# A change to a kernel

A Trainium2 kernel in Tile for eight cores. Each change is traced through the code before it is run; then its result is given, and at the end why.

## The inputs

From the reference program:

~~~python
D_MODEL = 2048
BATCH = 1
SEQ = 256
DEPTH = 1
HEAD_DIM = 128
DIFF_HEADS = D_MODEL // 512
DIFF_V_DIM = 2 * HEAD_DIM
FOX_HEADS = D_MODEL // 256
Q_BLOCK = 128
ROPE_THETA = 10000.0
N_GROUPS = 4
EXPERTS_PER_GROUP = 8
N_EXPERTS = N_GROUPS * EXPERTS_PER_GROUP
TOP_K = 2
EXPERT_FF = D_MODEL // 4
MOE_BLOCK = 128
LN_EPS = 1e-5
DEEPNORM_ALPHA = (2 * DEPTH) ** 0.25
DEEPNORM_BETA = (8 * DEPTH) ** -0.25
DIFF_QK_COLS = DIFF_HEADS * 2 * HEAD_DIM
DIFF_V_COLS = DIFF_HEADS * DIFF_V_DIM
FOX_QK_COLS = FOX_HEADS * HEAD_DIM
FOX_V_COLS = FOX_HEADS * HEAD_DIM
GATE_COLS = 2 * D_MODEL
IN_SIZES = (DIFF_QK_COLS, DIFF_QK_COLS, DIFF_V_COLS, FOX_QK_COLS, FOX_QK_COLS, FOX_V_COLS, FOX_HEADS, GATE_COLS)
IN_COLS = sum(IN_SIZES)
IN_SPLITS = tuple(np.cumsum(IN_SIZES)[:-1].tolist())
VALUE_SEGMENTS = (2, 5)
kernel_name = "hybrid_diffattn_fox_hmoe_deepnorm"
~~~

The reference program's inputs, by name, type and shape, before any split over the cores:

~~~text
x: bfloat16 [1, 256, 2048]
w_in: bfloat16 [1, 2048, 10248]
b_forget: bfloat16 [1, 8]
lam_q1: bfloat16 [1, 128]
lam_k1: bfloat16 [1, 128]
lam_q2: bfloat16 [1, 128]
lam_k2: bfloat16 [1, 128]
diff_norm_g: bfloat16 [1, 4, 256]
w_proj_diff: bfloat16 [1, 1024, 2048]
w_proj_fox: bfloat16 [1, 1024, 2048]
w_out: bfloat16 [1, 2048, 2048]
ln1_g: bfloat16 [1, 2048]
ln1_b: bfloat16 [1, 2048]
w_router_group: bfloat16 [1, 2048, 4]
b_router_group: bfloat16 [1, 4]
w_router_expert: bfloat16 [1, 4, 2048, 8]
b_router_expert: bfloat16 [1, 4, 8]
w_gate: bfloat16 [1, 32, 2048, 512]
w_up: bfloat16 [1, 32, 2048, 512]
w_down: bfloat16 [1, 32, 512, 2048]
ln2_g: bfloat16 [1, 2048]
ln2_b: bfloat16 [1, 2048]
~~~

## The kernel

This version passes the check below.

~~~python
import math
import numpy as np
import ml_dtypes
from concourse import mybir, bass
from concourse.libnrt import PhysicalAddress
from concourse.replica_groups import get_dma_mask_from_physical
BF = mybir.dt.bfloat16
F32 = mybir.dt.float32
FP = mybir.dt.float16
U32 = mybir.dt.uint32
AX = ("core_a", "core_b", "hbm")
AF = mybir.ActivationFunctionType
OP = mybir.AluOpType
XL = mybir.AxisListType
ALL = [list(range(8))]
ALPHA = 2.0 ** 0.25
LAM_INIT = 0.8 - 0.6 * math.exp(0.0)
EPS = 1e-5
SCALE = 128 ** -0.5
CAP = 64
def input_shard_spec():
    return {
        "w_gate": (None, AX, None, None),
        "w_up": (None, AX, None, None),
        "w_down": (None, AX, None, None),
        "w_proj_diff": (None, None, AX),
        "w_proj_fox": (None, None, AX),
        "w_out": (None, AX, None),
    }
def _tables():
    bf = ml_dtypes.bfloat16
    inv = 10000.0 ** (-np.arange(0, 128, 2, dtype=np.float32) / 128.0)
    ang = np.arange(256, dtype=np.float32)[:, None] * inv[None, :]
    cos = np.concatenate([np.cos(ang), np.cos(ang)], 1).T
    sin = np.concatenate([np.sin(ang), np.sin(ang)], 1).T
    rope = np.zeros((2, 128, 2, 256), np.float32)
    rope[0, :, 0], rope[0, :, 1] = cos, sin
    rope[1, :, 0], rope[1, :, 1] = 1.0, 0.0
    i = np.arange(128)
    ident = np.eye(128, dtype=np.float32)
    rot = np.zeros((128, 128), np.float32)
    for m in range(64):
        rot[m + 64, m] = -1.0
        rot[m, m + 64] = 1.0
    strict = (i[:, None] < i[None, :]).astype(np.float32)
    z = np.zeros((128, 240), np.float32)
    for r in range(8):
        for p in range(16):
            z[r * 16 + p, 112 + p] = 1.0
    s16 = np.zeros((128, 4, 128), np.float32)
    for k in range(4):
        for r in range(128):
            s16[k * 4 + (r // 16) % 4, k, r] = 1.0
    same = ((i[:, None] // 64 == i[None, :] // 64) & (i[:, None] % 16 == i[None, :] % 16)) * 0.25
    iota = np.broadcast_to(np.arange(1, 65, dtype=np.float32)[None], (128, 64))
    iota8 = np.broadcast_to(np.arange(8, dtype=np.float32)[None], (128, 8))
    ch = np.concatenate([ident, rot, strict, same, z, iota, iota8], 1).astype(np.float16)
    s16 = s16[0:16].reshape(16, 512).astype(bf)
    return rope, ch, s16
def kernel(tc, ins, outs):
    nc = tc.nc
    V, S, G, PE, SP = nc.vector, nc.scalar, nc.gpsimd, nc.tensor, nc.sync
    rope_np, ch_np, s16_np = _tables()
    rope_d = nc.inline_tensor(rope_np, name="rope_tab")
    ch_d = nc.inline_tensor(ch_np, name="ch_tab")
    s16_d = nc.inline_tensor(s16_np, name="s16_tab")
    md_np = np.zeros((2, 128, 4), np.float32)
    md_np[0, :, 0] = 1.0
    md_np[1, :, 1] = 1.0
    md_d = nc.inline_tensor(md_np, name="md_tab")
    from contextlib import ExitStack
    es2 = ExitStack()
    with ExitStack() as es:
        es.enter_context(tc.manual_schedule(engines={
            mybir.EngineType.PE, mybir.EngineType.DVE, mybir.EngineType.Activation, mybir.EngineType.SP, mybir.EngineType.Pool}))
        cst = es.enter_context(tc.sbuf_pool(name="cst", bufs=1))
        wp = es.enter_context(tc.sbuf_pool(name="wp", bufs=1))
        big = es.enter_context(tc.sbuf_pool(name="big", bufs=1))
        ps = es.enter_context(tc.psum_pool(name="ps", bufs=8))
        NW = 16
        S_preload = nc.scalar.preload_act_table_set
        DEPTH = 4
        issued = []
        smalls = []
        def spdma(out, in_, throttle=True):
            d = SP.dma_start(out=out, in_=in_)
            if throttle:
                if len(issued) >= DEPTH:
                    tc.add_manual_dep(d.ins, issued[-DEPTH].ins.name,
                                      mybir.DependencyInfo(mybir.DependencyClass.Sync, mybir.DependencyReason.DATA),
                                      reason="bounded prefetch queue")
                issued.append(d)
                if smalls:
                    o, i_ = smalls.pop(0)
                    SP.dma_start(out=o, in_=i_)
            return d
        def W(shape, name, dt=BF):
            return wp.tile(shape, dt, name=name, tag="w", bufs=NW)
        def C(shape, dt, name):
            return cst.tile(shape, dt, name=name)
        def T(shape, dt, name):
            return cst.tile(shape, dt, name=name, tag="t2k", bufs=8)
        def P(shape, dt=F32, name="pb"):
            t = ps.tile([128, 512], F32, name=name, tag="b", bufs=8)
            ap = t[:] if dt == F32 else t[:].bitcast(dt)
            return ap
        x = ins["x"][0]
        w_in = ins["w_in"][0].rearrange("(j p) c -> p j c", p=128)
        nc.scalar.preload_act_table_set("natural_log_exp_and_others")
        ch = C([128, 512 + 312], FP, "ch")
        S.dma_start(out=ch[:], in_=ch_d[:])
        identh, rotm, strict, same_h = (ch[:, k * 128:(k + 1) * 128] for k in range(4))
        selz = ch[:, 512:752]
        identb = C([128, 128], BF, "identb")
        V.tensor_copy(identb[:], identh)
        ident = identb[:]
        x_sb = W([128, 2, 2048], "x_sb")
        for hh in range(2):
            for b in range(2):
                spdma(x_sb[:, b, hh * 1024:(hh + 1) * 1024], x[b * 128:(b + 1) * 128, hh * 1024:(hh + 1) * 1024])
        pid = SP.partition_id()
        pida = S.partition_id()
        wf = C([128, 16, 2], BF, "wf")
        S.dma_start(out=wf[:], in_=w_in[:, :, bass.ds((pida % 4) * 2 + 6144, 2)])
        rope = big.tile([128, 2, 256], F32, name="rope", tag="C", bufs=1)
        S.dma_start(out=rope[:], in_=rope_d[bass.ds(pida // 4, 1)].rearrange("o p a t -> p (o a) t"))
        s16t = C([16, 512], BF, "s16t")
        S.dma_start(out=s16t[:], in_=s16_d[:])
        s16 = s16t[:].rearrange("p (k r) -> p k r", k=4)
        def Cap(shape, dt, name):
            return C(shape, dt, name)[:]
        mask, ones_b, ones_h = Cap([128, 128], BF, "mask"), Cap([128, 128], BF, "ones_b"), Cap([128, 128], FP, "ones_h")
        tri2, same4, nsame4 = Cap([128, 256], F32, "tri2"), Cap([128, 128], F32, "same4"), Cap([128, 128], F32, "nsame4")
        ident_f, epsc = Cap([128, 128], F32, "ident_f"), Cap([128, 4], F32, "epsc")
        iota_f = Cap([128, 72], F32, "iota_f")
        ones_f, iota1, iota8 = tri2[:, 128:256], iota_f[:, 0:64], iota_f[:, 64:72]
        def derive_tables():
            V.memset(ones_b, 1.0)
            V.memset(ones_h, 1.0)
            V.memset(tri2[:, 128:256], 1.0)
            V.memset(epsc, 0.0)
            V.memset(epsc[:, 1:2], EPS)
            V.tensor_scalar(mask, strict, -1e30, None, OP.mult)
            V.tensor_tensor(tri2[:, 0:128], strict, identh, OP.add)
            V.tensor_copy(same4, same_h)
            V.tensor_scalar(nsame4, same_h, -1.0, None, OP.mult)
            V.tensor_copy(ident_f, identh)
            V.tensor_copy(iota_f, ch[:, 752:824])
        base = pid * 256 + (pid // 4) * 2048
        wsec = {}
        def wload(nm, off, bb):
            t = W([128, 16, 256], "w" + nm)
            for hh in range(4):
                spdma(t[:, hh * 4:(hh + 1) * 4, :], w_in[:, hh * 4:(hh + 1) * 4, bass.ds(bb + off, 256)])
            wsec[nm] = t
        md = C([128, 4], F32, "md")
        bfg = C([128, 2], BF, "bfg")
        lamv = T([1, 4, 128], BF, "lamv")
        dng = C([128, 2], BF, "dng")
        xown = C([128, 512], BF, "xown")
        lnp = C([16, 512], BF, "lnp")
        wrr = C([128, 16, 4], BF, "wrr")
        wre = C([128, 4, 16, 8], BF, "wre")
        br = C([1, 40], BF, "br")
        V.memset(br[:, 4:8], -3e38)
        sm_ = smalls.append
        sm_((md[:], md_d[bass.ds(pid // 4, 1)].rearrange("o p a -> p (o a)")))
        sm_((bfg[:], ins["b_forget"][:, bass.ds((pid % 4) * 2, 2)].to_broadcast([128, 2])))
        for k, nm in enumerate(("lam_q1", "lam_k1", "lam_q2", "lam_k2")):
            sm_((lamv[:, k, :], ins[nm][:, :]))
        sm_((dng[:], ins["diff_norm_g"][0][bass.ds(pid % 4, 1)].rearrange("o (e p) -> p (o e)", p=128)))
        sm_((wrr[:], ins["w_router_group"][0].rearrange("(p j) g -> p j g", j=16)))
        for g in range(4):
            sm_((wre[:, g], ins["w_router_expert"][0, g].rearrange("(p j) e -> p j e", j=16)))
        for k, nm in enumerate(("ln1_g", "ln1_b", "ln2_g", "ln2_b")):
            sm_((lnp[k * 4:(k + 1) * 4, :], ins[nm].rearrange("o (q f) -> (o q) f", q=4)))
        for b in range(2):
            sm_((xown[b * 64:(b + 1) * 64, :], x[bass.ds(pid * 16 + b * 128, 16), :].rearrange("p (q f) -> q p f", q=4)))
        sm_((br[:, 0:4], ins["b_router_group"][:, :]))
        sm_((br[:, 8:40], ins["b_router_expert"][:, :, :].rearrange("o g e -> o (g e)")))
        gbase = pid * 256
        wload("k", 1024, base)
        wload("q", 0, base)
        wload("v", 2048, base)
        wload("g0", 6152, gbase)
        wload("g1", 8200, gbase)
        wg2 = [wsec["g0"], wsec["g1"]]
        wpj = W([128, 2, 8, 256], "wpj")
        for k, nm in enumerate(("w_proj_diff", "w_proj_fox")):
            for hh in range(2):
                spdma(wpj[:, k, hh * 4:hh * 4 + 4], ins[nm][0].rearrange("(j p) c -> p j c", p=128)[:, hh * 4:hh * 4 + 4, :])
        wout = W([128, 2, 2048], "wout")
        for hh in range(2):
            for k in range(2):
                spdma(wout[:, k, hh * 1024:(hh + 1) * 1024],
                      ins["w_out"][0, k * 128:(k + 1) * 128, hh * 1024:(hh + 1) * 1024])
        xT = W([128, 16, 256], "xT")
        for jj in range(4):
            tp = P(None, BF, "tp").rearrange("p (j t) -> p j t", j=4)
            for j4 in range(4):
                for b in range(2):
                    j = jj * 4 + j4
                    PE.transpose(tp[:, j4, b * 128:(b + 1) * 128], x_sb[:, b, j * 128:(j + 1) * 128], ident)
            (V.tensor_copy if jj % 2 == 0 else S.copy)(xT[:, jj * 4:(jj + 1) * 4, :], tp)
        derive_tables()
        qk = {}
        pqs = {}
        def proj_qk(nm):
            pq = P(None, F32, "pq").rearrange("p (h t) -> p h t", h=2)
            for h in range(2):
                for j in range(16):
                    PE.matmul(pq[:, h, :], wsec[nm][:, j, h * 128:(h + 1) * 128], xT[:, j, :],
                              start=j == 0, stop=j == 15)
            raw = T([128, 2, 256], FP, "raw" + nm)
            S.copy(raw[:], pq)
            t1 = T([128, 2, 256], F32, "t1" + nm)
            V.tensor_tensor(t1[:], pq, rope[:, 0:1, :].to_broadcast([128, 2, 256]), OP.mult)
            pqs[nm] = (raw, t1)
        def rope_qk(nm):
            raw, t1 = pqs[nm]
            pr = P(None, F32, "pr").rearrange("p (h t) -> p h t", h=2)
            PE.matmul(pr, rotm, raw[:], start=True, stop=True)
            t2 = T([128, 2, 256], F32, "t2" + nm)
            V.tensor_tensor(t2[:], pr, rope[:, 1:2, :].to_broadcast([128, 2, 256]), OP.mult)
            r = C([128, 2, 256], FP, "r" + nm)
            V.tensor_tensor(r[:], t1[:], t2[:], OP.add)
            qk[nm] = r
        proj_qk("k")
        pf = P(None, F32, "pf")
        for b in range(2):
            for j in range(16):
                PE.matmul(pf[:, b * 2:b * 2 + 2], xT[:, j, b * 128:(b + 1) * 128], wf[:, j, :],
                          start=j == 0, stop=j == 15)
        rope_qk("k")
        z = C([128, 4], F32, "zf")
        V.tensor_tensor(z[:].rearrange("p (b h) -> p b h", b=2), pf[:, 0:4].rearrange("p (b h) -> p b h", b=2),
                        bfg[:].unsqueeze(1).to_broadcast([128, 2, 2]), OP.add)
        za = C([128, 4], F32, "za")
        S.activation(za[:], z[:], AF.Abs)
        S.activation(za[:], za[:], AF.Exp, scale=-1.0)
        S.activation(za[:], za[:], AF.Ln, bias=1.0)
        nl = C([128, 4], F32, "nl")
        V.scalar_tensor_tensor(nl[:], z[:], 0.0, za[:], OP.min, OP.subtract)
        V.tensor_scalar(nl[:], nl[:], -1.0 / SCALE, md[:, 1:2], OP.mult, OP.mult)
        nlb = T([128, 4, 128], F32, "nlb")
        V.tensor_copy(nlb[:], nl[:].unsqueeze(2).to_broadcast([128, 4, 128]))
        proj_qk("q")
        lp = T([1, 2, 128], F32, "lp")
        ls = C([1, 8], F32, "ls")
        V.tensor_tensor(lp[:, 0, :], lamv[:, 0, :], lamv[:, 1, :], OP.mult)
        V.tensor_tensor(lp[:, 1, :], lamv[:, 2, :], lamv[:, 3, :], OP.mult)
        V.tensor_reduce(ls[:, 0:2], lp[:], XL.X, OP.add)
        S.activation(ls[:, 2:4], ls[:, 0:2], AF.Exp)
        V.tensor_tensor(ls[:, 4:5], ls[:, 3:4], ls[:, 2:3], OP.subtract)
        V.tensor_scalar(ls[:, 4:5], ls[:, 4:5], -LAM_INIT, None, OP.add)
        pv = P(None, F32, "pv").rearrange("p (b e) -> p b e", b=2)
        v_sb = C([128, 2, 256], FP, "v_sb")
        for b in range(2):
            for j in range(16):
                PE.matmul(pv[:, b, :], xT[:, j, b * 128:(b + 1) * 128], wsec["v"][:, j, :],
                          start=j == 0, stop=j == 15)
            if b == 0:
                rope_qk("q")
        plm = P(None, F32, "plm")
        PE.matmul(plm[:, 0:1], ones_f[0:1, :], ls[:, 4:5], start=True, stop=True)
        sc = C([128, 8], F32, "sc")
        V.tensor_copy(sc[:, 0:1], plm[:, 0:1])
        V.tensor_tensor(sc[:, 1:2], sc[:, 0:1], md[:, 0:1], OP.mult)
        V.tensor_tensor(sc[:, 2:3], sc[:, 1:2], md[:, 1:2], OP.add)
        gm = C([128, 2], F32, "gm")
        V.tensor_scalar(gm[:], dng[:], 1.0 - LAM_INIT, md[:, 0:1], OP.mult, OP.mult)
        V.tensor_scalar(gm[:], gm[:], md[:, 1:2], None, OP.add)
        mdh = C([128, 1], F32, "mdh")
        V.tensor_scalar(mdh[:], md[:, 0:1], -0.5, None, OP.mult)
        S.copy(v_sb[:], pv)
        pgs = {}
        def gate(k, c):
            if c == 0:
                pgs[k] = P(None, F32, "pg").rearrange("p (c t) -> p c t", c=2)
            for j in range(16):
                PE.matmul(pgs[k][:, c, :], wg2[k][:, j, c * 128:(c + 1) * 128], xT[:, j, :], start=j == 0, stop=j == 15)
        AT = [C([128, 2, 256], FP, f"AT{m}") for m in range(2)]
        sps = {}
        for i in range(2):
            n = 128 * (i + 1)
            for h in range(2):
                sp_ = P(None, F32, "sp")
                PE.matmul(sp_[:, 0:n], qk["q"][:, h, i * 128:(i + 1) * 128], qk["k"][:, h, 0:n], start=True, stop=False)
                PE.matmul(sp_[:, 0:n], nlb[:, h, :], tri2[:, 0:n], start=False, stop=False)
                if i == 1:
                    PE.matmul(sp_[:, 128:256], nlb[:, 2 + h, :], tri2[:, 0:128], start=False, stop=False)
                PE.matmul(sp_[:, n - 128:n], ident, mask, start=False, stop=True)
                sps[i, h] = sp_
        gate(0, 0)
        aa, prob, rs = {}, {}, {}
        mxs = {}
        for i in range(2):
            n = 128 * (i + 1)
            for h in range(2):
                sp_ = sps[i, h]
                mx = C([128, 2], F32, f"mx{i}{h}")
                mxs[i, h] = mx
                V.tensor_reduce(mx[:, 0:1], sp_[:, 0:n], XL.X, OP.max)
                V.tensor_scalar(mx[:, 0:1], mx[:, 0:1], -SCALE, None, OP.mult)
                pr_ = big.tile([128, n], F32, name=f"prob{i}{h}", tag="Y", bufs=4)
                S.activation(pr_[:], sp_[:, 0:n], AF.Exp, bias=mx[:, 0:1], scale=SCALE, accum_out=mx[:, 1:2])
                prob[i, h] = pr_
        for i in range(2):
            n = 128 * (i + 1)
            for h in range(2):
                ri = C([128, 1], F32, f"ri{i}{h}")
                V.reciprocal(ri[:], mxs[i, h][:, 1:2])
                rs[i, h] = ri
            cc_ = C([128, 3], F32, f"cc{i}")
            V.tensor_tensor(cc_[:, 0:1], rs[i, 1][:], sc[:, 1:2], OP.mult)
            V.tensor_tensor(cc_[:, 1:2], rs[i, 1][:], sc[:, 2:3], OP.mult)
            V.tensor_tensor(cc_[:, 2:3], rs[i, 0][:], md[:, 0:1], OP.mult)
            for m in range(2):
                tmp = T([128, n], F32, f"tmp{i}{m}")
                S.mul(tmp[:], prob[i, 1][:], cc_[:, m:m + 1])
                a = T([128, n], FP, f"a{i}{m}")
                V.scalar_tensor_tensor(a[:], prob[i, 0][:], rs[i, 0][:] if m == 0 else cc_[:, 2:3], tmp[:], OP.mult, OP.add)
                aa[i, m] = a
        gate(0, 1)
        for i in range(2):
            n = 128 * (i + 1)
            for m in range(2):
                tpa = P(None, FP, "tpa")
                for kt in range(i + 1):
                    PE.transpose(tpa[:, kt * 128:(kt + 1) * 128], aa[i, m][:, kt * 128:(kt + 1) * 128], identh)
                (S.copy if m == 0 else V.tensor_copy)(AT[m][:, 0:i + 1, i * 128:(i + 1) * 128],
                                                      tpa[:, 0:n].rearrange("p (k q) -> p k q", q=128))
        po = P(None, F32, "po").rearrange("p (e q) -> p e q", e=2)
        for m in range(2):
            PE.matmul(po[:, m, :], v_sb[:, 0, m * 128:(m + 1) * 128], AT[m][:, 0, :], start=True, stop=False)
            PE.matmul(po[:, m, 128:256], v_sb[:, 1, m * 128:(m + 1) * 128], AT[m][:, 1, 128:256], start=False, stop=True)
        sq = T([128, 2, 256], BF, "sq")
        S.activation(sq[:], po, AF.Square)
        wrc = T([128, 16, 40], BF, "wrc")
        V.memset(wrc[:, :, 4:8], 0.0)
        V.tensor_copy(wrc[:, :, 0:4], wrr[:])
        V.tensor_copy(wrc[:, :, 8:40].rearrange("p j (g e) -> p j g e", g=4), wre[:].rearrange("p g j e -> p j g e"))
        pws = []
        for hh in range(2):
            pw = P(None, BF, "pw").rearrange("p (j r) -> p j r", j=8)
            for j in range(8):
                PE.transpose(pw[0:40, j, :], wrc[:, hh * 8 + j, :], ident)
            pws.append(pw)
        pss = P(None, F32, "pss")
        for m in range(2):
            PE.matmul(pss[:, 0:256], ones_b, sq[:, m, :], start=m == 0, stop=m == 1)
        rr = T([128, 256], F32, "rr")
        epst = C([128, 1], F32, "epst")
        V.memset(epst[:], EPS)
        S.activation(rr[:], pss[:, 0:256], AF.Ln, bias=epst[:], scale=1.0 / 256)
        S.activation(rr[:], rr[:], AF.Exp, scale=mdh[:])
        gate(1, 0)
        gate(1, 1)
        oT = C([128, 2, 256], FP, "oT")
        for m in range(2):
            V.scalar_tensor_tensor(oT[:, m, :], po[:, m, :], gm[:, m:m + 1], rr[:], OP.mult, OP.mult)
        oA = big.tile([128, 8, 512], FP, name="oA", tag="A", bufs=1)
        rcv = big.tile([128, 2, 2048], FP, name="rcv", tag="C", bufs=1)
        cc1 = es2.enter_context(tc.collective(replica_groups=ALL, shared_outs=[oA[:], rcv[:]], sems=3))
        inc1 = cc1.remote_dma_broadcast_einops(oA[:], oT[:].rearrange("p e t -> p (e t)"), remote_sem=cc1.sems[0], repeat="R p f -> S p R f")
        cc1.wait_inc(cc1.sems[0], inc1, acquire=[oA[:]])
        wrT = W([40, 128, 16], "wrT")
        S_preload("silu_and_others")
        sg = [T([128, 2, 256], F32, f"sg{k}") for k in range(2)]
        S.activation(sg[0][:], pgs[0], AF.Tanh, scale=0.5)
        S.activation(sg[1][:], pgs[1], AF.Tanh, scale=0.5)
        S_preload("exp_and_others")
        for hh in range(2):
            V.tensor_copy(wrT[:, :, hh * 8:(hh + 1) * 8], pws[hh][0:40].rearrange("p j r -> p r j"))
        pw2 = P(None, BF, "pw2")[:, 0:640].rearrange("p (j c) -> p j c", j=16)
        wrTf = wrT[:].rearrange("c p j -> c (p j)")
        gb = C([128, 4, 512], BF, "gb")
        pgb = [P(None, F32, "pgb") for k in range(2)]
        for k in range(2):
            PE.matmul(pgb[k], s16[:, k, :], lnp[:], start=True, stop=True)
        for j in range(16):
            PE.transpose(pw2[:, j, :], wrTf[:, j * 128:(j + 1) * 128], ident[0:40, 0:40])
        for k in range(2):
            V.tensor_scalar(sg[k][:], sg[k][:], 0.5, 0.5, OP.mult, OP.add)
        S.copy(gb[:, 0, :], pgb[0])
        S.copy(gb[:, 1, :], pgb[1])
        wr = C([128, 16, 40], BF, "wr")
        V.tensor_copy(wr[:], pw2)
        pgb = [P(None, F32, "pgb") for k in range(2)]
        for k in range(2):
            PE.matmul(pgb[k], s16[:, 2 + k, :], lnp[:], start=True, stop=True)
            S.copy(gb[:, 2 + k, :], pgb[k])
        def pe_fill(n):
            pd = P(None, F32, "pd")
            for k in range(n):
                PE.matmul(pd, ident, xT[:, 0:2, :].rearrange("p a b -> p (a b)"), start=True, stop=True)
        mT = T([128, 2, 256], FP, "mT")
        pus = [P(None, F32, "pu").rearrange("p (c t) -> p c t", c=2) for k in range(2)]
        for c in range(2):
            for k in range(2):
                for j in range(8):
                    r, e = k * 4 + j // 2, j % 2
                    PE.matmul(pus[k][:, c, :], wpj[:, k, j, c * 128:(c + 1) * 128], oA[:, r, e * 256:(e + 1) * 256],
                              start=j == 0, stop=j == 7)
                V.tensor_tensor(sg[k][:, c], sg[k][:, c], pus[k][:, c], OP.mult)
            V.tensor_tensor(mT[:, c], sg[0][:, c], sg[1][:, c], OP.add)
        pin = big.tile([128, 2, 2048], FP, name="pin", tag="B", bufs=1)
        incs = []
        for b in range(2):
            pms = [P(None, F32, "pm") for n in range(4)]
            for k in range(2):
                for n in range(4):
                    PE.matmul(pms[n], mT[:, k, b * 128:(b + 1) * 128], wout[:, k, n * 512:(n + 1) * 512],
                              start=k == 0, stop=k == 1)
            for n in range(4):
                (V.tensor_copy if n % 2 == 0 else S.copy)(pin[:, b, n * 512:(n + 1) * 512], pms[n])
            incs.append(cc1.remote_dma_broadcast_einops(rcv[:, b], pin[:, b], remote_sem=cc1.sems[1 + b],
                                                        rearrange="R (S p) f -> S (R p) f"))
        xa = T([128, 512], F32, "xa")
        V.tensor_scalar(xa[:], xown[:], ALPHA, None, OP.mult)
        py1 = P(None, F32, "py1")
        PE.matmul(py1, ident_f, xa[:], start=True, stop=False)
        pe_fill(8)
        for b in range(2):
            cc1.wait_inc(cc1.sems[1 + b], incs[b], acquire=[rcv[:, b]])
        es2.close()
        nhalf = C([128, 1], F32, "nhalf")
        V.memset(nhalf[:], -0.5)
        def reduce_k(py, k, rows, stop):
            PE.matmul(py, selz[:, 112 - 16 * k:240 - 16 * k], rows, start=False, stop=stop)
        def stat_ps():
            pst = P(None, F32, "pst")
            PE.matmul(pst[:, 0:3], same4, epsc[:, 0:3], start=True, stop=False)
            return pst
        def layer_norm(py, pst, kg, name, dst):
            st = C([128, 6], F32, "st" + name)
            V.bn_stats(st[:], py)
            mv = C([128, 2], F32, "mv" + name)
            V.bn_aggr(mv[:], st[:])
            PE.matmul(pst[:, 2:3], nsame4, mv[:, 0:1], start=False, stop=False)
            V.scalar_tensor_tensor(mv[:, 1:2], mv[:, 0:1], mv[:, 0:1], mv[:, 1:2], OP.mult, OP.add)
            PE.matmul(pst[:, 0:2], same4, mv[:], start=False, stop=True)
            m2 = C([128, 4], F32, "m2" + name)
            V.tensor_copy(m2[:, 0:3], pst[:, 0:3])
            V.scalar_tensor_tensor(m2[:, 3:4], m2[:, 0:1], m2[:, 2:3], m2[:, 1:2], OP.mult, OP.add)
            rstd = C([128, 1], F32, "rstd" + name)
            G.tensor_tensor(rstd[:], m2[:, 3:4], nhalf[:], OP.pow)
            t = T([128, 512], F32, "lnt" + name)
            V.scalar_tensor_tensor(t[:], py, m2[:, 0:1], gb[:, kg, :], OP.subtract, OP.mult)
            V.scalar_tensor_tensor(dst, t[:], rstd[:], gb[:, kg + 1, :], OP.mult, OP.add)
            return t, rstd
        pst1 = stat_ps()
        for k in range(8):
            reduce_k(py1, k, rcv[:, k // 4, (k % 4) * 512:(k % 4 + 1) * 512], k == 7)
        hb = C([128, 512], FP, "hb")
        t1_, rstd1 = layer_norm(py1, pst1, 0, "1", hb[:])
        hA = big.tile([128, 4096], FP, name="hA", tag="A", bufs=1)
        wc = C([128, 2, 4], F32, "wc")
        cc2 = es2.enter_context(tc.collective(replica_groups=ALL, shared_outs=[hA[:], wc[:]], sems=2))
        inc3 = cc2.remote_dma_broadcast_einops(hA[:], hb[:], remote_sem=cc2.sems[0], repeat="R (k p) f -> S (R p) (k f)", sizes={"k": 8})
        ph = P(None, FP, "ph")
        for f in range(4):
            PE.transpose(ph[:, f * 128:(f + 1) * 128], hb[:, f * 128:(f + 1) * 128], identh)
        hTq = T([128, 4, 4, 32], FP, "hTq")
        phv = ph[:, 0:512].rearrange("p (f b q t) -> p f b q t", f=4, b=2, q=4)
        S.copy(hTq[:, :, :, 16:32], phv[:, :, 1])
        V.tensor_copy(hTq[:, :, :, 0:16], phv[:, :, 0])
        pl = P(None, F32, "pl")
        PE.matmul(pl[0:32, 0:40], ones_b[0:1, 0:32], br[:], start=True, stop=False)
        for f in range(4):
            for q in range(4):
                PE.matmul(pl[0:32, 0:40], hTq[:, f, q, :], wr[:, q * 4 + f, :], start=False, stop=q + f == 6)
        mg = C([32, 8], F32, "mg")
        V.max(mg[:], pl[0:32, 0:8])
        ig = C([32, 8], U32, "ig")
        V.max_index(ig[:], mg[:], pl[0:32, 0:8])
        igf = C([32, 2], F32, "igf")
        V.tensor_copy(igf[:, 0:1], ig[:, 0:1])
        V.tensor_scalar(igf[:, 1:2], mg[:, 0:1], -1.0, None, OP.mult)
        ge = C([32, 5], F32, "ge")
        S.activation(ge[:, 0:4], pl[0:32, 0:4], AF.Exp, bias=igf[:, 1:2], accum_out=ge[:, 4:5])
        oh = C([32, 4], F32, "oh")
        V.tensor_scalar(oh[:], iota8[0:32, 0:4], igf[:, 0:1], None, OP.is_equal)
        sm = T([32, 4, 8], F32, "sm")
        V.tensor_tensor(sm[:], pl[0:32, 8:40].rearrange("p (g e) -> p g e", g=4), oh[:].unsqueeze(2).to_broadcast([32, 4, 8]), OP.mult)
        sel = C([32, 8], F32, "sel")
        V.tensor_reduce(sel[:], sm[:].rearrange("p g e -> p e g"), XL.X, OP.add)
        m8 = C([32, 8], F32, "m8")
        V.max(m8[:], sel[:])
        w12 = C([32, 3], F32, "w12")
        V.tensor_tensor(w12[:, 2:3], m8[:, 1:2], m8[:, 0:1], OP.subtract)
        S.activation(w12[:, 1:2], w12[:, 2:3], AF.Exp)
        S_preload("silu_and_others")
        i8 = C([32, 8], U32, "i8")
        V.max_index(i8[:], m8[:], sel[:])
        i8f = C([32, 2], F32, "i8f")
        V.tensor_copy(i8f[:], i8[:, 0:2])
        V.tensor_scalar(w12[:, 0:1], w12[:, 1:2], 1.0, ge[:, 4:5], OP.add, OP.mult)
        V.reciprocal(w12[:, 0:1], w12[:, 0:1])
        r8 = C([32, 2, 8], F32, "r8")
        V.tensor_scalar(r8[:, 0, :], iota8[0:32, :], i8f[:, 0:1], w12[:, 0:1], OP.is_equal, OP.mult)
        V.tensor_tensor(w12[:, 1:2], w12[:, 1:2], w12[:, 0:1], OP.mult)
        V.tensor_scalar(r8[:, 1, :], iota8[0:32, :], i8f[:, 1:2], w12[:, 1:2], OP.is_equal, OP.mult)
        V.tensor_tensor(r8[:, 0, :], r8[:, 0, :], r8[:, 1, :], OP.add)
        wrt = C([32, 4, 8], F32, "wrt")
        V.tensor_tensor(wrt[:], r8[:, 0:1, :].to_broadcast([32, 4, 8]), oh[:].unsqueeze(2).to_broadcast([32, 4, 8]), OP.mult)
        hf = C([128, 512], F32, "hf")
        V.tensor_scalar(hf[:], t1_[:], rstd1[:], ALPHA, OP.mult, OP.mult)
        V.scalar_tensor_tensor(hf[:], gb[:, 1, :], ALPHA, hf[:], OP.mult, OP.add)
        py2 = P(None, F32, "py2")
        PE.matmul(py2, ident_f, hf[:], start=True, stop=False)
        pst2 = stat_ps()
        pe_fill(8)
        inc4 = cc2.remote_dma_broadcast_einops(wc[:], wrt[:].rearrange("p g e -> p (g e)"), remote_sem=cc2.sems[1],
                                               rearrange="R (b p) (S e) -> S (R p) b e", sizes={"b": 2})
        cc2.wait_inc(cc2.sems[0], inc3, acquire=[hA[:]])
        cc2.wait_inc(cc2.sems[1], inc4, acquire=[wc[:]])
        es2.close()
        mk = C([128, 2, 4], FP, "mk")
        V.tensor_scalar(mk[:], wc[:], 0.0, None, OP.is_gt)
        pp = P(None, F32, "pp")
        PE.matmul(pp[:, 0:8], strict, mk[:].rearrange("p b e -> p (b e)"), start=True, stop=False)
        PE.matmul(pp[:, 4:8], ones_h, mk[:, 0, :], start=False, stop=True)
        pos = C([128, 2, 4], F32, "pos")
        V.scalar_tensor_tensor(pos[:].rearrange("p b e -> p (b e)"), pp[:, 0:8], 1.0,
                               mk[:].rearrange("p b e -> p (b e)"), OP.add, OP.mult)
        sel0 = C([128, 2, 4, CAP], FP, "sel0")
        s0f = sel0[:].rearrange("p b e s -> p (b e) s")
        V.tensor_tensor(s0f, iota1.unsqueeze(1).to_broadcast([128, 8, CAP]),
                        pos[:].rearrange("p b e -> p (b e)").unsqueeze(2).to_broadcast([128, 8, CAP]), OP.is_equal)
        hv = hA[:].rearrange("p (b d) -> p b d", b=2)
        xg = big.tile([128, 16, 4 * CAP], FP, name="xg", tag="C", bufs=1)
        for j2 in range(8):
            px = P(None, F32, "px").rearrange("p (j s) -> p j s", j=2)
            for jj in range(2):
                j = j2 * 2 + jj
                for b in range(2):
                    PE.matmul(px[:, jj, :], hv[:, b, j * 128:(j + 1) * 128], sel0[:, b].rearrange("p e s -> p (e s)"),
                              start=b == 0, stop=b == 1)
            (V.tensor_copy if j2 % 2 == 0 else S.copy)(xg[:, j2 * 2:j2 * 2 + 2, :], px)
        selw = C([128, 2, 4, CAP], FP, "selw")
        V.tensor_tensor(selw[:].rearrange("p b e s -> p (b e) s"), s0f,
                        wc[:].rearrange("p b e -> p (b e)").unsqueeze(2).to_broadcast([128, 8, CAP]), OP.mult)
        ysb = [big.tile([128, 2, 512], FP, name=f"ysb{n}", tag="Y", bufs=4) for n in range(4)]
        sT = C([128, 2, 2, 128], FP, "sT")
        we, wd = {}, {}
        def load_gu(e):
            for nm in ("w_gate", "w_up"):
                src = ins[nm][0, e].rearrange("(j p) f -> p j f", p=128)
                for hh in range(2):
                    t = W([128, 8, 512], f"{nm}{e}{hh}")
                    for h2 in range(4):
                        spdma(t[:, h2 * 2:h2 * 2 + 2, :], src[:, hh * 8 + h2 * 2:hh * 8 + h2 * 2 + 2, :])
                    we[e, nm, hh] = t
        def load_d(e, hh):
            srcd = ins["w_down"][0, e].rearrange("(f p) d -> p f d", p=128)
            t = W([128, 2, 4, 512], f"wd{e}{hh}")
            for n in range(2):
                for h2 in range(2):
                    c0 = (hh * 2 + n) * 512
                    spdma(t[:, n, h2 * 2:h2 * 2 + 2, :], srcd[:, h2 * 2:h2 * 2 + 2, c0:c0 + 512])
            wd[e, hh] = t
        hTs = {}
        def gate_up(e):
            pgu = P(None, F32, "pgu").rearrange("p (g f s) -> p g f s", g=2, f=4)
            for gi, nm in enumerate(("w_gate", "w_up")):
                for j in range(16):
                    for f in range(4):
                        PE.matmul(pgu[:, gi, f, :], we[e, nm, j // 8][:, j % 8, f * 128:(f + 1) * 128],
                                  xg[:, j, e * CAP:(e + 1) * CAP],
                                  start=gi + j + f == 0, stop=(gi, j, f) == (1, 15, 3))
            sl = big.tile([128, 4, CAP], F32, name="sl", tag="sl", bufs=2)
            S.activation(sl[:], pgu[:, 0], AF.Silu)
            hT = big.tile([128, 4, CAP], BF, name="hT", tag="hT", bufs=2)
            V.tensor_tensor(hT[:], sl[:], pgu[:, 1], OP.mult)
            hTs[e] = hT
        def down_pair(e0, c0, c1, py):
            w = c1 - c0
            for f in range(4):
                for e in (e0, e0 + 1):
                    o0 = (e % 2) * 64
                    PE.matmul(py[o0:o0 + 64, 0:w], hTs[e][:, f, :], wd[e, c0 // 1024][:, (c0 // 512) % 2, f, c0 % 512:c0 % 512 + w],
                              start=f == 0, stop=f == 3)
        load_gu(0)
        load_gu(1)
        for hh in range(2):
            load_d(0, hh)
            load_d(1, hh)
        load_gu(2)
        load_gu(3)
        chunks = [(0, 512), (512, 1024), (1024, 1536), (1536, 1792), (1792, 2048)]
        for e in (2, 3):
            for hh in range(2):
                wd[e, hh] = W([128, 2, 4, 512], f"wd{e}{hh}")
        for c0, c1 in chunks:
            for e in (2, 3):
                srcd = ins["w_down"][0, e].rearrange("(f p) d -> p f d", p=128)
                st = wd[e, c0 // 1024][:, (c0 // 512) % 2]
                fs = 2 if c1 - c0 == 512 else 4
                for f0 in range(0, 4, fs):
                    spdma(st[:, f0:f0 + fs, c0 % 512:c0 % 512 + c1 - c0], srcd[:, f0:f0 + fs, c0:c1])
        gate_up(0)
        pT = P(None, FP, "pT")
        for pr2 in range(2):
            for b in range(2):
                k = pr2 * 2 + b
                PE.transpose(pT[:, k * 128:(k + 1) * 128], selw[:, b, pr2 * 2:pr2 * 2 + 2, :].rearrange("p e s -> p (e s)"), identh)
        gate_up(1)
        V.tensor_copy(sT[:].rearrange("p a b t -> p (a b t)"), pT[:, 0:512])
        for n in range(4):
            py = P(None, F32, "pyd")
            down_pair(0, n * 512, n * 512 + 512, py)
            (V.tensor_copy if n % 2 == 0 else S.copy)(ysb[n][:, 0, :], py)
        gate_up(2)
        gate_up(3)
        pin2_ = big.tile([128, 4, 2, 512], FP, name="pin2", tag="B", bufs=1)
        rcv2_ = big.tile([128, 4, 2, 512], FP, name="rcv2", tag="A", bufs=1)
        pin2 = [pin2_[:, n] for n in range(4)]
        rcv2 = [rcv2_[:, n] for n in range(4)]
        fin = big.tile([128, 8, 512], BF, name="fin", tag="C", bufs=1)
        cc3 = es2.enter_context(tc.collective(replica_groups=ALL, shared_outs=[rcv2_[:], fin[:]], sems=len(chunks) + 1))
        incs, pms = [], {}
        def comb(c, k):
            c0, c1 = chunks[c]
            n, o, w = c0 // 512, c0 % 512, c1 - c0
            if k == 0:
                pms[c] = [P(None, F32, "pc") for b in range(2)]
            for b in range(2):
                PE.matmul(pms[c][b][:, 0:w], sT[:, k, b, :], ysb[n][:, k, o:o + w], start=k == 0, stop=k == 1)
        comb(0, 0)
        for c, (c0, c1) in enumerate(chunks):
            n, o, w = c0 // 512, c0 % 512, c1 - c0
            py = P(None, F32, "pyd")
            down_pair(2, c0, c1, py)
            V.tensor_copy(ysb[n][:, 1, o:o + w // 2], py[:, 0:w // 2])
            S.copy(ysb[n][:, 1, o + w // 2:o + w], py[:, w // 2:w])
            if c + 1 < len(chunks):
                comb(c + 1, 0)
            comb(c, 1)
            for b in range(2):
                (V.tensor_copy if b == 0 else S.copy)(pin2[n][:, b, o:o + w], pms[c][b][:, 0:w])
            incs.append(cc3.remote_dma_broadcast_einops(rcv2[n][:, :, o:o + w], pin2[n][:, :, o:o + w],
                                                        remote_sem=cc3.sems[c], rearrange="R (S p) b f -> S (R p) b f"))
        for c, (c0, c1) in enumerate(chunks):
            n, o, w = c0 // 512, c0 % 512, c1 - c0
            cc3.wait_inc(cc3.sems[c], incs[c], acquire=[rcv2[n][:, :, o:o + w]])
            for b in range(2):
                reduce_k(py2[:, o:o + w], b * 4 + n, rcv2[n][:, b, o:o + w], c == len(chunks) - 1 and b == 1)
        ob = T([128, 512], BF, "ob")
        layer_norm(py2, pst2, 2, "2", ob[:])
        phys_of = {}
        for ph_ in range(128):
            phys_of[PhysicalAddress.from_phys(ph_).to_logical()] = PhysicalAddress.from_phys(ph_)
        fsem = cc3.sems[len(chunks)]
        for arm in tc.SwitchCoreId([mybir.EngineType.Pool, mybir.EngineType.SP, mybir.EngineType.Activation], n=128):
            r = arm.logical % 8
            first = arm.logical - r
            dst = phys_of[first]
            mask_ = get_dma_mask_from_physical(arm.pa.phys, dst.phys)
            cc3.remote_dma(fin[:, r, :], ob[:], remote_sem=fsem, pid=dst.pnc, routing_id=dst.rid, dma_engine_mask=mask_)
            if r == 0:
                total = sum(bin(get_dma_mask_from_physical(phys_of[first + k].phys, dst.phys)).count("1") for k in range(8))
                cc3.wait_inc(fsem, total, acquire=[fin[:]])
                for k in range(8):
                    b, q = k // 4, k % 4
                    (SP if k % 2 == 0 else S).dma_start(
                        out=outs[0][0, b * 128:(b + 1) * 128, q * 512:(q + 1) * 512].rearrange("(r p) f -> p r f", p=16),
                        in_=fin[k * 16:(k + 1) * 16])
        es2.close()
~~~

## The check

Each version is built for the chip and then run in the instruction-level simulator with its race detector on. The run must end, and the outputs must be finite and agree with the reference within bounds. A version can fail by a data race, a semaphore race, a deadlock, NaN or inf, wrong values, a read of memory that it has not written, or a refusal by the build. The simulator fills memory that was never written with NaN and refuses most reads of bytes that still belong to an earlier tile. Tile gives a tile its slot at its first write; tiles of one tag take their slots in the order in which the code first writes them, while other ready work may be reordered; a deadlock over slots is found when the kernel is built.

## Change 1, to the kernel above

~~~diff
--- before.py
+++ after.py
@@ -8,6 +8,7 @@
 F32 = mybir.dt.float32
 FP = mybir.dt.float16
 U32 = mybir.dt.uint32
+I32 = mybir.dt.int32
 AX = ("core_a", "core_b", "hbm")
 AF = mybir.ActivationFunctionType
 OP = mybir.AluOpType
@@ -18,6 +19,7 @@
 EPS = 1e-5
 SCALE = 128 ** -0.5
 CAP = 64
+LIM = 64
 def input_shard_spec():
     return {
         "w_gate": (None, AX, None, None),
@@ -520,7 +522,9 @@
         V.tensor_scalar(mk[:], wc[:], 0.0, None, OP.is_gt)
         pp = P(None, F32, "pp")
         PE.matmul(pp[:, 0:8], strict, mk[:].rearrange("p b e -> p (b e)"), start=True, stop=False)
-        PE.matmul(pp[:, 4:8], ones_h, mk[:, 0, :], start=False, stop=True)
+        PE.matmul(pp[:, 4:8], ones_h, mk[:, 0, :], start=False, stop=False)
+        PE.matmul(pp[:, 8:12], ones_h, mk[:, 0, :], start=False, stop=False)
+        PE.matmul(pp[:, 8:12], ones_h, mk[:, 1, :], start=False, stop=True)
         pos = C([128, 2, 4], F32, "pos")
         V.scalar_tensor_tensor(pos[:].rearrange("p b e -> p (b e)"), pp[:, 0:8], 1.0,
                                mk[:].rearrange("p b e -> p (b e)"), OP.add, OP.mult)
@@ -528,6 +532,12 @@
         s0f = sel0[:].rearrange("p b e s -> p (b e) s")
         V.tensor_tensor(s0f, iota1.unsqueeze(1).to_broadcast([128, 8, CAP]),
                         pos[:].rearrange("p b e -> p (b e)").unsqueeze(2).to_broadcast([128, 8, CAP]), OP.is_equal)
+        cnt = C([1, 1], F32, "cnt")
+        V.tensor_reduce(cnt[:], pp[0:1, 8:12], XL.X, OP.max)
+        cnt_i = C([1, 1], I32, "cnt_i")
+        V.tensor_copy(cnt_i[:], cnt[:])
+        wov = C([128, 2, 4], F32, "wov")
+        V.scalar_tensor_tensor(wov[:], pos[:], float(LIM), wc[:], OP.is_gt, OP.mult)
         hv = hA[:].rearrange("p (b d) -> p b d", b=2)
         xg = big.tile([128, 16, 4 * CAP], FP, name="xg", tag="C", bufs=1)
         for j2 in range(8):
@@ -612,10 +622,50 @@
             down_pair(0, n * 512, n * 512 + 512, py)
             (V.tensor_copy if n % 2 == 0 else S.copy)(ysb[n][:, 0, :], py)
         gate_up(2)
+        pin2_ = big.tile([128, 4, 2, 512], FP, name="pin2", tag="B", bufs=1)
+        G.memset(pin2_[:], 0.0)
+        pin2 = [pin2_[:, n] for n in range(4)]
+        n_max = nc.values_load(cnt_i[0:1, 0:1], engines=[mybir.EngineType.PE, mybir.EngineType.DVE, mybir.EngineType.Activation],
+                               min_val=0, max_val=256)
+        with tc.If(n_max > LIM):
+            hTa = W([128, 16, 256], "hTa", FP)
+            for j4 in range(4):
+                pt = P(None, FP, "pt").rearrange("p (j t) -> p j t", j=4)
+                for j in range(4):
+                    for b in range(2):
+                        PE.transpose(pt[:, j, b * 128:(b + 1) * 128], hv[:, b, (j4 * 4 + j) * 128:(j4 * 4 + j + 1) * 128], identh)
+                V.tensor_copy(hTa[:, j4 * 4:(j4 + 1) * 4, :], pt)
+            for e in range(4):
+                acc = []
+                for nm in ("w_gate", "w_up"):
+                    halves = [P(None, F32, "ov").rearrange("p (f t) -> p f t", f=2) for _ in range(2)]
+                    src = ins[nm][0, e].rearrange("(j p) f -> p j f", p=128)
+                    wt = [W([128, 8, 512], f"ov{nm}{e}{hh}") for hh in range(2)]
+                    for hh in range(2):
+                        S.dma_start(out=wt[hh][:], in_=src[:, hh * 8:(hh + 1) * 8, :])
+                    for f in range(4):
+                        for j in range(16):
+                            PE.matmul(halves[f // 2][:, f % 2, :], wt[j // 8][:, j % 8, f * 128:(f + 1) * 128], hTa[:, j, :],
+                                      start=j == 0 and f % 2 == 0, stop=j == 15 and f % 2 == 1)
+                    acc.append(halves)
+                ha = T([128, 4, 256], FP, f"ha{e}")
+                for k in range(2):
+                    sa = T([128, 2, 256], F32, f"sa{e}{k}")
+                    S.activation(sa[:], acc[0][k], AF.Silu)
+                    V.tensor_tensor(ha[:, 2 * k:2 * k + 2, :], sa[:], acc[1][k], OP.mult)
+                srcd = ins["w_down"][0, e].rearrange("(f p) d -> p f d", p=128)
+                wt = [W([128, 4, 1024], f"ovd{e}{hh}") for hh in range(2)]
+                for hh in range(2):
+                    S.dma_start(out=wt[hh][:], in_=srcd[:, :, hh * 1024:(hh + 1) * 1024])
+                for b in range(2):
+                    for n in range(4):
+                        pyo = P(None, F32, "pyo")
+                        for f in range(4):
+                            PE.matmul(pyo, ha[:, f, b * 128:(b + 1) * 128], wt[n // 2][:, f, (n % 2) * 512:(n % 2 + 1) * 512],
+                                      start=f == 0, stop=f == 3)
+                        V.scalar_tensor_tensor(pin2[n][:, b, :], pyo, wov[:, b, e:e + 1], pin2[n][:, b, :], OP.mult, OP.add)
         gate_up(3)
-        pin2_ = big.tile([128, 4, 2, 512], FP, name="pin2", tag="B", bufs=1)
-        rcv2_ = big.tile([128, 4, 2, 512], FP, name="rcv2", tag="A", bufs=1)
-        pin2 = [pin2_[:, n] for n in range(4)]
+        rcv2_ = W([128, 4, 2, 512], "rcv2", FP)
         rcv2 = [rcv2_[:, n] for n in range(4)]
         fin = big.tile([128, 8, 512], BF, name="fin", tag="C", bufs=1)
         cc3 = es2.enter_context(tc.collective(replica_groups=ALL, shared_outs=[rcv2_[:], fin[:]], sems=len(chunks) + 1))
@@ -625,8 +675,10 @@
             n, o, w = c0 // 512, c0 % 512, c1 - c0
             if k == 0:
                 pms[c] = [P(None, F32, "pc") for b in range(2)]
+                for b in range(2):
+                    PE.matmul(pms[c][b][:, 0:w], identh, pin2[n][:, b, o:o + w], start=True, stop=False)
             for b in range(2):
-                PE.matmul(pms[c][b][:, 0:w], sT[:, k, b, :], ysb[n][:, k, o:o + w], start=k == 0, stop=k == 1)
+                PE.matmul(pms[c][b][:, 0:w], sT[:, k, b, :], ysb[n][:, k, o:o + w], start=False, stop=k == 1)
         comb(0, 0)
         for c, (c0, c1) in enumerate(chunks):
             n, o, w = c0 // 512, c0 % 512, c1 - c0
~~~

### Trace

1. Hunks in order.
 - `I32` and `LIM = 64` added.
 - `pp`: two more matmuls into columns 8:12; `stop` moves to the last.
 - `cnt`, `cnt_i`, `wov`: three small `cst` tiles.
 - `pin2_` (tag B) created earlier and zeroed by Pool; `values_load` on PE, DVE, Activation.
 - An `If` body: tag "w" (`hTa`, `ov…`, `ovd…`), tag "b" (`pt`, `ov`, `pyo`), tag "t2k" (`ha`, `sa`), read-modify-write of `pin2`.
 - `rcv2_` moves from tag A to tag "w".
 - `comb`: an identity matmul of `pin2` opens each `pc` group.

2. `pp` bits. Does `pp[:, 8:12]` with `start=False` add to stale data? The first matmul, on 0:8 with `start=True`, clears the bits of the whole bank over all four quadrants and sets those of columns 0..7. The Trainium skill (PSUM) states that a matmul without the flag overwrites where the bit is clear and adds where it is set. So 8:12 first receives the block 0 totals, then adds block 1's. Columns 4:8 still receive their one addition. `stop` has no effect on chip, by the same page; `pst` already ends its last `stop` on columns 0:2 while column 2 is read.

3. Count. `cnt` reduces `pp[0:1, 8:12]`: one PSUM input, fp32 out. Sums of 0/1 values up to 256 are exact, so the cast to `cnt_i` is exact and lies within `max_val=256`. Writers of `cnt_i`: one DVE copy, far ahead of the `values_load` that reads it.

4. `wov`: `pos` is 1-based and zero for unrouted tokens. `pos > 64` selects exactly those that `iota1` (1..64) cannot match, so no token is counted twice. `wc` and `pos` are [128,2,4] F32 in SBUF; scalar 64.0 is an immediate.

5. SBUF space. Tag w: 16 x 8192 = 131072. t2k: 8 x 2048 = 16384. big: A, B, C 8192 each, Y 4 x 2048, sl 2 x 1024, hT 2 x 512 = 35840. Together 183296. The `cst` tiles, padded to 32 bytes: through `iota_f` 6656; through `br` 10048; `rk`, `rq` to 12096; through `v_sb` 13248; through `AT` 15392; through `oT` 16768; `gb` 20864; `wr` 22144; layer norm, `hb`, `wc` to 23488; router tiles to 24000; `hf` 26048; `mk`, `pos` 26112; `sel0`, `selw`, `sT` 29184. Old total 212480. Three new tiles at 32 bytes give 212576, against about 212,800 (about 208 KiB). It fits with about 200 bytes left. `hTa` is 16*256*2 = 8192 and `rcv2_` is 4*2*512*2 = 8192, so the w slot does not grow; `ha` and `sa` are 2048 each, so t2k does not either.

6. Tag "w" in the `If`: can the slots run out? Order: 10 early tiles end with `wrT`; 11-18 gate/up 0,1; 19-22 down 0,1; 23-30 gate/up 2,3; 31-34 down 2,3. At the `If`, `gate_up(2)` has finished with 23-26 and `down_pair(0)` with 19-22. Held: 27-30 for `gate_up(3)` and 31-34 for `down_pair(2)`, eight slots. Eight remain. `hTa` takes one for the whole body, leaving seven. Expert 0 takes 2 gate, 2 up, 2 down: six. Expert 1's gate pair needs one slot beyond the free one, released by expert 0's gate matmuls, which are earlier on PE. The last expert is the same. With a fixed rotation, tile 43 would meet held tile 27, but slots come from a free pool, so that cycle does not form.

7. PSUM slots. `py2` and `pst2` stay held, leaving six. Four `pt` pass one at a time. Per expert, four `halves` plus `pyo` in the remaining two; `pyo` recycles after its DVE operation. The next expert's `halves` wait for Silu and multiply, both earlier on their engines. No cycle.

8. Operands in the body. `pt` is 4*256 fp16 = 2048 bytes, one bank. In `halves`, `start` falls at f even, j=0; f odd, j=0 finds columns 256..511 clear and overwrites. For f=1 the matmuls follow those of f=0, in the same bank, and do not clear it. `ha` fp16 against bf16 `wt` mixes dtypes as `wpj` against `oA` does. The final DVE operation has one PSUM input (`pyo`), one SBUF tensor and a [128,1] fp32 scalar. Engines in the body: PE, DVE and Activation (its DMAs included), exactly the three given to `values_load`.

9. Does `hA` survive for `hTa`? Tag A's next tile was `rcv2_`, which has left that tag; nothing follows `hA` there. `xg` in tag C is held until `gate_up(3)`, and `fin` is created afterwards. Both reads see their own tile.

10. `pin2_`. The previous tag B tile is `pin`, whose sends belong to the first collective; the slot release orders the memset behind them. The memset covers all 4*2*512 elements, so `comb` reads zeros even when the branch is skipped. Pool on SBUF is legal.

11. `comb`: trips. c=0, k=0: identity matmuls with `start=True` on both `pc` banks, then `sT[:, 0, b]` adds; k=1 adds again. At c=3, `comb(4, 0)` reads `pin2[3][:, b, 256:512]` while chunk 3 later writes 0:256; disjoint. Evacuation overwrites `pin2` of chunk c only after the `comb(c, 0)` read and through `pms[c]`, which depends on it. Rows are tokens of block b in both `pyo` and `pms`, so the sum is aligned.

12. `rcv2_` in a w slot: can a peer write it while this core still reads old weights? The slot is given at build time, so the address is equal on all cores, and the tile is a shared output of `cc3`, entered after the `If`. The receive tile's slot release precedes the collective's readiness, the mechanism by which `rcv2_` followed `hA`. Whether an untaken branch leaves the semaphores as later waiters expect is Tile's own accounting; the printed lines place no hand-written wait across it.

13. Skipped or taken, the result is the same function: skipped adds zeros, taken adds the overflow at fp16 rounding.

14. Weighing: no fault found. The riskiest new access is the remote write into `rcv2_` in a recycled weight slot; `shared_outs=[rcv2_[:], fin[:]]` closes it. Remaining doubt lies in the margin of about 200 bytes and the runtime branch under a manual schedule. The forecast is a pass.

Verdict before the run: it passes the check (chance of passing: 71 in 100).

### Result

The version deadlocked.

~~~text
concourse.bass_interp.DeadlockException: Deadlock detected!
Tile pt_1537 (needed by I-1535, BassTileConditionalBlock from kernel.py::630) is waiting for a slot of tag 'b' of pool 'ps' (bufs=8); only 2 of that tag's slots are held (by pst_869, py2_867), but this control-flow block can't start until as many are free as its body uses.
If the tiles on a line above must be live at the same time, raise bufs= for their tag or give some of them another tag.
Core 0, ins I-2374, InstMatmult from kernel.py::579 deadlocked waiting for instruction I-1535, BassTileConditionalBlock from kernel.py::630 to start in instruction I-2374
Core 0, ins I-2374, InstMatmult from kernel.py::579 deadlocked waiting for instruction I-2368, InstMatmult from kernel.py::664 to start in instruction I-2374
Core 0, ins I-2375, InstMatmult from kernel.py::579 deadlocked waiting for instruction I-2374, InstMatmult from kernel.py::579 to start in instruction I-2375
Core 0, ins I-2375, InstMatmult from kernel.py::579 deadlocked waiting for instruction I-2368, InstMatmult from kernel.py::664 to start in instruction I-2375
Core 0, ins I-2376, InstMatmult from kernel.py::579 deadlocked waiting for instruction I-2375, InstMatmult from kernel.py::579 to start in instruction I-2376
Core 0, ins I-2377, InstMatmult from kernel.py::579 deadlocked waiting for instruction I-2374, InstMatmult from /op
~~~

## Trying a fix

The message says that the conditional block cannot start until as many slots of tag 'b' are free as its body uses; `pst_869` and `py2_867` hold two of eight, so six can be free. The body creates four `pt`, sixteen `halves` and 32 `pyo`, so it likely claims all eight. Both held tiles are read only after `gate_up(3)`, whose matmul I-2374 waits for the block. The fault is the repeated `P(...)` calls inside `tc.If`. Tag "w" has the same slip: 25 body tiles, while `gate_up(3)` and `down_pair(2)` hold eight of 16. The repair must bound both counts: six PSUM tiles and seven weight tiles, created once and rewritten. Raising `bufs` is no way out: PSUM has eight banks and SBUF about 200 bytes left. The message is cut at its end.

~~~diff
--- before.py
+++ after.py
@@ -630,6 +630,10 @@
         with tc.If(n_max > LIM):
             hTa = W([128, 16, 256], "hTa", FP)
+            pt = P(None, FP, "pt").rearrange("p (j t) -> p j t", j=4)
+            ovp = [[P(None, F32, "ov").rearrange("p (f t) -> p f t", f=2) for _ in range(2)] for _ in range(2)]
+            pyo = P(None, F32, "pyo")
+            ovw = [[W([128, 8, 512], f"ovw{g}{hh}") for hh in range(2)] for g in range(2)]
+            ovd = [W([128, 4, 1024], f"ovd{hh}") for hh in range(2)]
             for j4 in range(4):
-                pt = P(None, FP, "pt").rearrange("p (j t) -> p j t", j=4)
                 for j in range(4):
                     for b in range(2):
@@ -638,8 +642,8 @@
             for e in range(4):
                 acc = []
-                for nm in ("w_gate", "w_up"):
-                    halves = [P(None, F32, "ov").rearrange("p (f t) -> p f t", f=2) for _ in range(2)]
+                for gi, nm in enumerate(("w_gate", "w_up")):
+                    halves = ovp[gi]
                     src = ins[nm][0, e].rearrange("(j p) f -> p j f", p=128)
-                    wt = [W([128, 8, 512], f"ov{nm}{e}{hh}") for hh in range(2)]
+                    wt = ovw[gi]
                     for hh in range(2):
                         S.dma_start(out=wt[hh][:], in_=src[:, hh * 8:(hh + 1) * 8, :])
@@ -655,10 +659,9 @@
                     V.tensor_tensor(ha[:, 2 * k:2 * k + 2, :], sa[:], acc[1][k], OP.mult)
                 srcd = ins["w_down"][0, e].rearrange("(f p) d -> p f d", p=128)
-                wt = [W([128, 4, 1024], f"ovd{e}{hh}") for hh in range(2)]
+                wt = ovd
                 for hh in range(2):
                     S.dma_start(out=wt[hh][:], in_=srcd[:, :, hh * 1024:(hh + 1) * 1024])
                 for b in range(2):
                     for n in range(4):
-                        pyo = P(None, F32, "pyo")
                         for f in range(4):
                             PE.matmul(pyo, ha[:, f, b * 128:(b + 1) * 128], wt[n // 2][:, f, (n % 2) * 512:(n % 2 + 1) * 512],
~~~

The body now has six tiles of tag 'b' beside the two held and seven of tag "w" beside eight held, so it can start whether the block counts tiles or peak slots. Rewriting one tile for each expert rests on Tile's tracking of earlier readers, which lie earlier in the code. The six leave no spare PSUM slot. The remaining risk is what the deadlock hid: tag "t2k", the untaken branch, and the receive buffer in a weight slot. Chance of passing: 72 in 100.

The patched version was refused by the build.

~~~text
ValueError: tc.If if_I-1535: instruction I-4852 in arm block tile_context_88_test_kernel_if_I-1535_false executes on engine SP, but the condition value is only available on Activation, DVE, PE — engines without the condition value skip the If's arms entirely, so this work would never execute and anything synchronizing with it would deadlock at the join. Make the condition value available on SP (e.g. values_load(..., engines=...) or alloc_registers(..., engines=...) that include it), or move this work out of the If.
~~~

### A second try, on top of the first

The run shows the slot deadlock gone: the build gets past it and refuses a fault that the deadlock hid. The message says that instruction I-4852, in the false arm of `if_I-1535`, executes on SP, while the condition value exists only on Activation, DVE and PE. The change writes no false arm and issues the body's DMAs from `S`, so I-4852 is likely an instruction that Tile added, perhaps for the slots or counts left by the `spdma` loads. The line that set it off is the `engines=` list of `values_load`, which covers only the engines of the written body. The repair has to supply the value on SP. No line written in the If runs on SP. Pool is added as well.

~~~diff
--- before.py
+++ after.py
@@ -626,5 +626,6 @@
         G.memset(pin2_[:], 0.0)
         pin2 = [pin2_[:, n] for n in range(4)]
-        n_max = nc.values_load(cnt_i[0:1, 0:1], engines=[mybir.EngineType.PE, mybir.EngineType.DVE, mybir.EngineType.Activation],
+        n_max = nc.values_load(cnt_i[0:1, 0:1], engines=[mybir.EngineType.PE, mybir.EngineType.DVE, mybir.EngineType.Activation,
+                                                         mybir.EngineType.SP, mybir.EngineType.Pool],
                                min_val=0, max_val=256)
         with tc.If(n_max > LIM):
~~~

With the value on all five engines, no engine skips the arms, whatever Tile places in them. SP and Pool now branch too, but every weight prefetch and the memset stand before the If, and every send of the third collective after it, so no cycle of waits appears. The slot counts stay at six and seven. What remains open is a fault behind this refusal, in the join or in the receive buffer's recycled slot. Chance of passing: 77 in 100.

The patched version passed the check.

The run confirms the patched version as a whole, in the simulator and not on a chip. It cures both faults. The output does not show which arm ran, so it does not show that the body of the If computes the right values. The body gives up its rotation: one `pyo` and one weight set serve all experts. No run tested the "w" hunk alone. That Tile added I-4852, and that Pool belongs in the list, were guesses.

## Why change 1 failed

The rule comes from the message: a control-flow block starts only once as many slots of a tag are free as its body uses. Tiles released within the body do not help it to start. Before the change no control-flow block created tiles, so each tile could take its slot as an earlier one was released, and two long-held PSUM tiles did no harm.

The demand is not the number of tiles created. The patched version still makes twelve "t2k" tiles in the body, four `ha` and eight `sa`, against `bufs=8`, and it builds. A likely reading is that the demand stops at the tag's `bufs`; a body that makes at least that many tiles can then not start where a tile of that tag that it does not use, such as `py2` here, lives across the block.

The second fault has its own rule: an engine without the condition value skips both arms, so every engine on which an arm has an instruction needs that value. That includes an arm that the code never writes out.

On a chip. The build stops while the instructions are being ordered, so no program exists and nothing reaches a chip.

The trace in hindsight. Step 7 went wrong: "`pyo` recycles after its DVE operation." It treated the body like straight-line code, in which one tile's release feeds the next, and asked only whether a slot is free when each tile is reached. Its conclusion "No cycle." is therefore false, although it had already noted that `py2` and `pst2` stay held.

Step 6 made the same assumption for tag "w": "slots come from a free pool". Its eight free slots are correct, but its argument about expert 0's gate releases does not show that the block can start. The message does not name that tag, and no run tested it alone. Step 5 measured `ha` and `sa` by size only; their count did no harm, as the patched version keeps it.

Step 8 listed the engines of the written body, "exactly the three given to `values_load`". The second message shows that this list was too short: the false arm had an instruction on SP.

To carry over. When a Tile `If` body allocates pool tiles, compare for each tag the slots that the body may claim, up to `bufs`, with those left beside tiles that stay live past the block. Do not credit recycling within the body. Give the condition value to every engine that has an instruction in either arm, those that Tile places there included.
